# A change to a kernel

A Trainium2 kernel in Tile. Each change is traced through the code before it is run; then its result is given, and at the end why.

## The inputs

From the reference program:

~~~python
D_MODEL = 1024
BATCH = 1
SEQ = 1024
DEPTH = 1
S5_WIDTH = D_MODEL // 2
S5_GROUP = 16
S5_GROUPS = S5_WIDTH // S5_GROUP
S5_STATE = 64
ATTN_HEADS = 8
HEAD_DIM = 64
ATTN_WIDTH = ATTN_HEADS * HEAD_DIM
Q_BLOCK = 128
FFN_HIDDEN = int(math.ceil(8 * D_MODEL / 3 / 256)) * 256
N_ADA = 6
RMS_EPS = 1e-6
IN_SIZES = (S5_WIDTH, ATTN_WIDTH, ATTN_WIDTH, ATTN_WIDTH, D_MODEL, D_MODEL)
IN_SPLITS = tuple(int(s) for s in np.cumsum(IN_SIZES)[:-1])
IN_WIDTH = int(sum(IN_SIZES))
kernel_name = "hybrid_s5_stickbreaking_adaln_block"
_drawn_inputs = setup_inputs
def setup_inputs(seed: int = 0) -> dict:
    key = jax.random.key(seed)
    ks = jax.random.split(key, 26)
    f32 = jnp.float32
    D, L, G, P, GS = D_MODEL, DEPTH, S5_GROUPS, S5_STATE, S5_GROUP
    def nrm(k, shape, s):
        return jax.random.normal(k, shape, f32) * s
    return {
        "x": nrm(ks[0], (BATCH, SEQ, D), 1.0),
        "c": nrm(ks[1], (BATCH, D), 1.0),
        "w_ada": nrm(ks[2], (L, D, N_ADA * D), 0.1 * D ** -0.5),
        "b_ada": nrm(ks[3], (L, N_ADA * D), 0.1),
        "norm1_g": 1.0 + nrm(ks[4], (L, D), 0.01),
        "w_in": nrm(ks[5], (L, D, IN_WIDTH), D ** -0.5),
        "lam_re": -0.5 + nrm(ks[6], (L, G, P), 0.01),
        "lam_im": jnp.pi * jnp.arange(P, dtype=f32)[None, None, :] + nrm(ks[7], (L, G, P), 0.01),
        "log_dt": jax.random.uniform(ks[8], (L, G), f32, math.log(1e-3), math.log(1e-1)),
        "b_re": nrm(ks[9], (L, G, P, GS), (2.0 * GS) ** -0.5),
        "b_im": nrm(ks[10], (L, G, P, GS), (2.0 * GS) ** -0.5),
        "c_re": nrm(ks[11], (L, G, GS, P), (2.0 * P) ** -0.5),
        "c_im": nrm(ks[12], (L, G, GS, P), (2.0 * P) ** -0.5),
        "d_skip": nrm(ks[13], (L, G, GS), 1.0),
        "w_glu": nrm(ks[14], (L, S5_WIDTH, S5_WIDTH), S5_WIDTH ** -0.5),
        "b_glu": nrm(ks[15], (L, S5_WIDTH), 0.02),
        "w_a": nrm(ks[16], (L, S5_WIDTH, D), S5_WIDTH ** -0.5),
        "w_b": nrm(ks[17], (L, ATTN_WIDTH, D), ATTN_WIDTH ** -0.5),
        "w_o": nrm(ks[18], (L, D, D), D ** -0.5),
        "norm2_g": 1.0 + nrm(ks[19], (L, D), 0.01),
        "w_ffn_gate": nrm(ks[20], (L, D, FFN_HIDDEN), D ** -0.5),
        "w_ffn_up": nrm(ks[21], (L, D, FFN_HIDDEN), D ** -0.5),
        "w_ffn_down": nrm(ks[22], (L, FFN_HIDDEN, D), FFN_HIDDEN ** -0.5),
        "norm_f_g": 1.0 + nrm(ks[23], (D,), 0.01),
    }
def setup_inputs(seed=0):
    import zlib
    import numpy as np
    out = dict(_drawn_inputs(seed))
    spreads = {}
    factors = {'norm1_g': 8.0,
     'lam_re': 64.0,
     'lam_im': 64.0,
     'log_dt': 64.0,
     'b_re': 64.0,
     'b_im': 64.0,
     'c_re': 64.0,
     'c_im': 64.0,
     'd_skip': 2.8,
     'w_glu': 8.0,
     'b_glu': 64.0,
     'norm2_g': 32.291,
     'norm_f_g': 32.829}
    for name, (base, spread) in spreads.items():
        noise = np.random.default_rng([zlib.crc32(name.encode()), seed]).standard_normal(out[name].shape)
        drawn = base * np.exp(spread * noise) if base else spread * noise
        out[name] = __import__('jax').numpy.asarray(drawn.astype(out[name].dtype))
    for name, factor in factors.items():
        out[name] = (out[name] * factor).astype(out[name].dtype)
    return out
~~~

## The kernel

This version passes the check below. Parts that the changes do not touch are left out, as marked.

~~~python
import math
from contextlib import ExitStack
import concourse.bass as bass
import concourse.tile as tile
from concourse import mybir
from concourse._compat import with_exitstack
from concourse.masks import make_identity
F32 = mybir.dt.float32
F32R = mybir.dt.float32r
I32 = mybir.dt.int32
AF = mybir.ActivationFunctionType
ALU = mybir.AluOpType
PSUM = bass.MemoryType.PSUM
# ... lines 14 to 22 left out
class S5:
    def __init__(self, tc, pool, work, psum, ident, lam_reT, lam_imT, log_dtT, b_re, b_im, c_re, c_im, d_skip):
        self.tc, self.nc = tc, tc.nc
        self.pool, self.work, self.psum, self.ident = pool, work, psum, ident
# ... lines 27 to 64 left out
        return self.work.tile([128, 16], F32, name="tmp", bufs=24)
    def steps(self):
        pool, work, tmp = self.pool, self.work, self.tmp
        lre, lim, ldt = self.rows
        v = self.nc.vector
        tt, ts, stt = v.tensor_tensor, v.tensor_scalar, v.scalar_tensor_tensor
        dt, ar, th, n, r = (tmp() for _ in range(5))
        self.vexp(dt, ldt, tmp)
        tt(ar, lre, dt, ALU.mult)
# ... lines 74 to 79 stand in the diff
            for k in (TP1, TP2, TP3):
                stt(th, n, -k, th, ALU.mult, ALU.add)
        reduce(n, th)
        yield
        names = ("ang", "an", "aw", "sa", "ca")
        ang, an, w, s, c = (work.tile([128, 16, 8], F32, name=k, bufs=1) for k in names)
        v.tensor_copy(ang[:, :, 0], th)
        for k in range(7):
            ts(ang[:, :, k + 1], th, 8.0 * 2 ** k, None, ALU.mult)
        reduce(an, ang)
        ph = ang
        ts(ph, ang, 0.5, None, ALU.mult)
        tt(w, ph, ph, ALU.mult)
        yield
        ts(s, w, 1.0 / math.factorial(13), None, ALU.mult)
# ... lines 95 to 100 stand in the diff
        ts(c, c, 1.0, None, ALU.add)
        yield
        s2 = an
        self.wr = wr = pool.tile([128, 16, 8], F32, name="wr")
        self.wi = wi = pool.tile([128, 16, 8], F32, name="wi")
        tt(s2, s, s, ALU.mult)
        ts(wr, s2, -2.0, 1.0, ALU.mult, ALU.add)
        stt(wi, s, 2.0, c, ALU.mult, ALU.mult)
        s2, cn, sn = s2[:, :, 0], wr[:, :, 0], wi[:, :, 0]
        self.lpr = lpr = pool.tile([128, 16, 9], F32, name="lpr")
        self.lpi = lpi = pool.tile([128, 16, 9], F32, name="lpi")
        t1 = work.tile([128, 16, 9], F32, name="lpt1", bufs=1)
        t2 = work.tile([128, 16, 9], F32, name="lpt2", bufs=1)
        v.memset(lpr[:, :, 0:1], 1.0)
        v.memset(lpi[:, :, 0:1], 0.0)
        tt(lpr[:, :, 1], r, cn, ALU.mult)
        tt(lpi[:, :, 1], r, sn, ALU.mult)
        for a in (1, 2, 4):
            b = [128, 16, a]
            self.cmul(v, lpr[:, :, a + 1:2 * a + 1], lpi[:, :, a + 1:2 * a + 1],
                      lpr[:, :, 1:a + 1], lpi[:, :, 1:a + 1],
                      lpr[:, :, a:a + 1].broadcast_to(b), lpi[:, :, a:a + 1].broadcast_to(b),
# ... lines 123 to 127 left out
        yield
        nr, d, zr, zi, q = tmp(), tmp(), tmp(), tmp(), tmp()
        ni = lpi[:, :, 1]
        tt(q, r, s2, ALU.mult)
        stt(nr, q, -2.0, r, ALU.mult, ALU.add)
        ts(nr, nr, -1.0, None, ALU.add)
# ... lines 134 to 146 left out
        yield
    def load(self):
# ... lines 149 to 151 left out
        nc.sync.dma_start(out=self.br, in_=b_re.rearrange("o (r g) p i -> (o g p) r i", g=2))
        nc.sync.dma_start(out=self.bi, in_=b_im.rearrange("o (r g) p i -> (o g p) r i", g=2))
        self.cl = []
        for srcs in ((c_re, c_im), (c_im, c_re)):
            cl = work.tile([128, 4, 2, 64], F32, name="cl", bufs=2)
            for k, src in enumerate(srcs):
                nc.sync.dma_start(out=cl[:, :, k], in_=src.rearrange("o (t g) i p -> (o g i) t p", t=4))
            self.cl.append(cl)
        self.dsk = pool.tile([32, 16], F32, name="dsk")
# ... lines 161 to 168 stand in the diff
        self.bbi = bbi = pool.tile([128, 16, 16], F32, name="bbi")
        sh = [128, 16, 16]
        self.cmul(v, bbr, bbi, br, bi, zr.unsqueeze(2).broadcast_to(sh), zi.unsqueeze(2).broadcast_to(sh), t1, t2)
        self.bst = bst = pool.tile([128, 16, 2, 16], F32, name="bst")
        self.A = A = pool.tile([128, 16, 2, 9], F32, name="A")
        self.B = B = pool.tile([128, 16, 2, 9], F32, name="B")
# ... lines 175 to 186 stand in the diff
            ps = self.psum.tile([128, 512], F32, name="tp")
            for t in range(4):
                nc.tensor.transpose(ps[:, 128 * t:128 * t + 128], cl[:, t].rearrange("p a b -> p (a b)"), self.ident)
            nc.scalar.copy(dst.rearrange("p g i -> p (g i)"), ps)
        self.dT = pool.tile([16, 32], F32, name="dT")
        ps = self.psum.tile([128, 512], F32, name="tp")
        nc.tensor.transpose(ps[0:16, 0:32], self.dsk, self.ident[0:32, 0:32])
        nc.vector.tensor_copy(self.dT, ps[0:16, 0:32])
    def phases(self):
# ... lines 196 to 207 left out
    def inject(self, m):
        nc, work, v = self.nc, self.work, self.nc.vector
        r0 = slice(4 * m, 4 * m + 4)
        er, ei = (work.tile([128, 4, 8, 16], F32, name="e", bufs=2) for _ in range(2))
        p1, p2 = (work.tile([128, 4, 4, 16], F32, name=k, bufs=1) for k in ("p1", "p2"))
        nc.scalar.copy(er[:, :, 7], self.bbr[:, r0])
        nc.scalar.copy(ei[:, :, 7], self.bbi[:, r0])
        for n in (1, 2, 4):
            src, dst = slice(8 - n, 8), slice(8 - 2 * n, 8 - n)
            sh = [128, 4, n, 16]
            self.cmul(v, er[:, :, dst], ei[:, :, dst], er[:, :, src], ei[:, :, src],
                      self.lpr[:, r0, n:n + 1].unsqueeze(3).broadcast_to(sh),
                      self.lpi[:, r0, n:n + 1].unsqueeze(3).broadcast_to(sh),
                      p1[:, :, :n], p2[:, :, :n])
        inj = work.tile([128, 2, 4, 128], F32, name="inj")
        for k, e in ((0, er), (1, ei)):
            ps = self.psum.tile([128, 512], F32, name="s5a")
            for r in range(4):
                nc.tensor.transpose(ps[:, 128 * r:128 * r + 128], e[:, r].rearrange("p j i -> p (j i)"), self.ident)
            nc.scalar.copy(inj[:, k].rearrange("p r q -> p (r q)"), ps)
        self.inj = inj
    def outputs(self, m):
        nc, work = self.nc, self.work
        v, gp = nc.vector, nc.gpsimd
        g0 = slice(8 * m, 8 * m + 8)
        o = work.tile([128, 8, 9, 16], F32, name="o")
        A = self.A.rearrange("p r g e -> p (r g) e")
        B = self.B.rearrange("p r g e -> p (r g) e")
        for h in range(2):
# ... lines 237 to 242 left out
            v.tensor_tensor(ot, cs, B[:, gs].unsqueeze(3).broadcast_to(sh), ALU.mult)
            v.tensor_tensor(os, cb, A[:, gs].unsqueeze(3).broadcast_to(sh), ALU.mult)
            v.tensor_tensor(os, os, ot, ALU.add)
        rt = work.tile([16, 8, 128], F32, name="rt", bufs=1)
        bst = self.bst.rearrange("p r g i -> p (r g) i")
        for h in range(2):
            ps = self.psum.tile([128, 512], F32, name="s5a")
            for q in range(4):
                g = 4 * h + q
                nc.tensor.matmul(ps[0:16, 128 * q:128 * q + 128], lhsT=bst[:, 8 * m + g],
                                 rhs=o[:, g, 0:8].rearrange("p e i -> p (e i)"), start=True, stop=True)
            nc.scalar.copy(rt[:, 4 * h:4 * h + 4].rearrange("p g q -> p (g q)"), ps[0:16])
        dd = work.tile([16, 8, 16], F32, name="dd", bufs=1)
        sh = [16, 8, 16]
        v.tensor_tensor(dd, self.ident[0:16, 0:16].unsqueeze(1).broadcast_to(sh),
                        self.dT[:, g0].unsqueeze(2).broadcast_to(sh), ALU.mult)
        v.tensor_tensor(rt[:, :, 0:16], rt[:, :, 0:16], dd, ALU.add)
        tz = work.tile([128, 8, 128], F32, name="tz")
        gp.memset(tz, 0.0)
        for j in range(8):
            eng = nc.sync if j % 2 else nc.scalar
            eng.dma_start(out=tz[16 * j:16 * j + 16, :, 16 * j:128], in_=rt[:, :, 0:128 - 16 * j])
        self.o, self.tz = o, tz
    def run(self, m, u_src, y_dst, more):
# ... lines 267 to 309 left out
        for hf in range(2):
# ... lines 311 to 317 left out
            nc.scalar.copy(y[:, 4 * hf:4 * hf + 4].rearrange("p g c -> p (g c)"), p)
# ... lines 319 to 323 left out
P = 128
KT = 8
# ... lines 326 to 330 left out
GB = 2
# ... lines 332 to 353 left out
    def tile(self, shape, dtype, name=None):
        pool, tag, *bufs = self.pools[self.n % len(self.pools)]
        self.n += 1
        return pool.tile(shape, dtype, name=tag, bufs=bufs[0] if bufs else None)
class Again:
    def __init__(self, tiles):
        self.tiles, self.n = tiles, 0
    def tile(self):
        self.n += 1
        return self.tiles[self.n % len(self.tiles)]
# ... lines 364 to 366 left out
class Block:
    def __init__(self, tc, ins, out):
        self.tc, self.nc = tc, tc.nc
        self.i, self.out = ins, out
        self.turn = self.turn4 = 0
    def pool(self, name, bufs=1, space=None, side="left"):
# ... lines 373 to 375 left out
    def weight(self, src, scale=None, lo_eng=None, hi_eng=None, first=None, ring=None):
# ... lines 377 to 384 left out
        if scale is not None:
            sv = st.rearrange("p (a b) -> p a b", b=src.shape[-1]) if len(src.shape) == 3 else st
            nc.gpsimd.tensor_tensor(sv, sv, scale, ALU.mult)
        if hi_eng is None:
            nc.scalar.copy(h, st)
# ... lines 390 to 393 left out
    def next_ring(self):
        self.turn += 1
        return self.wring[(self.turn - 1) % len(self.wring)]
    def operand(self, a, b=None, op=None, tiles=None, add=None, lo=None, stage=None):
# ... lines 398 to 406 left out
        nc.scalar.copy(h, a)
        self.last_lo = (lo or nc.vector).tensor_tensor(l, a, h.bitcast(F32), ALU.subtract)
        return h, l
    def rstd(self, pool, ss, n):
        nc = self.nc
        v, y, a = (pool.tile([P, n], F32, name=x) for x in ("rv", "ry", "ra"))
        nc.vector.tensor_scalar(v, ss, 1.0 / 1024.0, 1e-6, ALU.mult, ALU.add)
        self.after(nc.scalar.activation(y, v, AF.Ln), self.fence)
        nc.scalar.activation(y, y, AF.Exp, scale=-0.5)
        nc.vector.tensor_tensor(a, y, y, ALU.mult)
        nc.vector.tensor_tensor(a, a, v, ALU.mult)
        nc.vector.tensor_scalar(a, a, -0.5, 1.5, ALU.mult, ALU.add)
        nc.vector.tensor_tensor(y, y, a, ALU.mult)
        return y
    def rstd_s(self, ss, y, h, b=None):
        act = self.nc.scalar.activation
        b, bh = b or (self.eps[:, 0:1], self.eps[:, 1:2])
        self.after(act(y, ss, AF.Ln, bias=b, scale=1.0 / 1024.0), self.fence)
        self.root = act(y, y, AF.Exp, scale=-0.5)
        act(h, ss, AF.Identity, bias=bh, scale=-0.5 / 1024.0)
        self.nc.scalar.mul(h, h, y)
        act(h, h, AF.Identity, bias=self.eps[:, 2:3], scale=y)
        self.nc.scalar.mul(y, y, h)
        return y
    def rstd_p(self, ss, y, h, b=None):
        act, ts = self.nc.scalar.activation, self.nc.gpsimd.tensor_scalar
        b, bh = b or (self.eps[:, 0:1], self.eps[:, 1:2])
        act(y, ss, AF.Ln, bias=b, scale=1.0 / 1024.0)
        act(y, y, AF.Exp, scale=-0.5)
        ts(h, ss, -0.5 / 1024.0, bh, ALU.mult, ALU.add)
        ts(h, h, y, y, ALU.mult, ALU.mult)
        ts(y, h, 1.5, y, ALU.add, ALU.mult)
# ... lines 439 to 447 left out
    def consts(self, const):
        nc, i = self.nc, self.i
        self.cond = const.tile([P, KT], F32, name="cond")
        nc.sync.dma_start(out=self.cond, in_=i["c"].rearrange("o (p k) -> (o p) k", k=KT))
        nc.scalar.activation(self.cond, self.cond, AF.Silu)
        self.exp_ln()
        self.ident = const.tile([P, P], F32, name="ident")
        make_identity(nc, self.ident)
        self.ones_r = const.tile([P, P], F32R, name="ones")
        nc.vector.tensor_scalar(self.ones_r, self.ident, 0.0, 1.0, ALU.mult, ALU.add)
        self.ones = self.ones_r.bitcast(F32)
    def rows(self, const):
        nc, i = self.nc, self.i
        self.rows_ = rows = const.tile([P, P], F32, name="rows")
        self.ld = ld = const.tile([16, 2], F32, name="ld")
# ... lines 463 to 468 left out
    def small(self, const, pp):
        nc, rows = self.nc, self.rows_
        nc.vector.tensor_copy(rows[0:16].rearrange("p (a b) -> p a b", a=2), self.ld.unsqueeze(2).broadcast_to([16, 2, 64]))
        self.cols = const.tile([P, P], F32, name="cols")
        ps = pp.tile([P, 512], F32, name="mm")
        nc.tensor.transpose(ps[:, 0:P], rows, self.ident)
        nc.vector.tensor_copy(self.cols, ps[:, 0:P])
    def start(self, const, up, s5p):
        nc, i = self.nc, self.i
        E = mybir.EngineType
        ss = const.tile([P, KT], F32, name="ss1")
        x_v = i["x"].rearrange("o (t p) d -> p (o t) d", p=P)
        w_v = i["w_ada"].rearrange("o (p k) n -> (o p) k n", k=KT)
        u_v = i["w_in"][0].rearrange("(k p) n -> p k n", p=P)
        self.hT = [[self.PA.tile([P, 2, 512], F32R, name="pa") for _ in range(KT)], []]
        with self.pool("s0", 1, side="right") as sp, self.pool("s0a", 1, side="right") as ap, self.pool("s5t", 1, side="right") as st, \
                self.pool("s0p", 1, PSUM) as pp, self.pool("s0t", 2, PSUM) as tp, self.pool("s0x", 1, PSUM) as xp, self.pool("s0m", 2, PSUM) as mp, \
                self.tc.manual_schedule(engines={E.PE, E.Activation, E.DVE, E.Pool, E.SP}):
            x = [None] * KT
            ps = pp.tile([P, 2, KT], F32, name="adap")
            mod = const.tile([P, 2, KT], F32, name="mod1")
            G = const.tile([P, KT], F32, name="G1")
            ws, us, ada, turned = [None] * 4, [None] * 4, {}, {}
            def load(h):
                for t in range(4 * h, 4 * h + 4):
                    x[t] = sp.tile([P, 1024], F32, name="x", bufs=KT)
                    nc.sync.dma_start(out=x[t], in_=x_v[:, t])
            def u_load(a):
                self.turn += 1
                ring = self.wring[a] if a < 3 else (ap, "u3h", "u3l", self.wring[0][3], "ws", 2)
                pool, ht, lt, spool, stag, sbufs = ring
                w = spool.tile([P, 1024], F32, name=stag, bufs=sbufs)
                nc.sync.dma_start(out=w.rearrange("p (k n) -> p k n", n=512), in_=u_v[:, 2 * a:2 * a + 2, 0:512])
                us[a] = w, pool.tile([P, 1024], F32R, name=ht), pool.tile([P, 1024], F32R, name=lt)
            def u_split(a):
                w, h, l = us[a]
                nc.scalar.copy(h, w)
                nc.vector.tensor_tensor(l, w, h.bitcast(F32), ALU.subtract)
                ws[a] = self.w3((h, l), 512)
            def ada_load(g):
                ada[g] = []
                for q in range(2):
                    for a in range(2):
                        w = self.PB.tile([P, 4, 256], F32, name="pb")
                        n = 1024 * q + 256 * g
                        self.last_ada = nc.sync.dma_start(out=w, in_=w_v[:, 4 * a:4 * a + 4, n:n + 256])
                        ada[g].append(w)
            def ada_products(g):
                t = xp.tile([P, 512], F32, name="mm")
                for q in range(2):
                    for k in range(KT):
                        self.ada_mm(t[:, 256 * q:256 * q + 256], k, ada[g][2 * q + k // 4][:, k % 4])
                ada[g] = ap.tile([P, 512], F32, name="acc", bufs=2)
                nc.scalar.copy(ada[g], t)
            def ada_sums(g):
                for q in range(2):
                    for j in range(2):
                        c = 256 * q + P * j
                        nc.tensor.matmul(ps[:, q, 2 * g + j:2 * g + j + 1], lhsT=ada[g][:, c:c + P], rhs=self.ones[:, 0:1], start=True, stop=True)
                s = slice(2 * g, 2 * g + 2)
# ... lines 529 to 559 stand in the diff
                    for m in ms:
                        for n, (a, b) in enumerate(((0, 0), (1, 0), (0, 1))):
                            nc.tensor.matmul(acc[m], lhsT=ws[k // 2][a][:, k % 2, P * m:P * m + P], rhs=self.hT[h][k][:, b], start=k + n == 0, stop=k + n == KT + 1)
            def store(h, m):
                u = up.tile([P, 8, 64], F32, name="us", bufs=4)
                self.upin = (nc.vector.tensor_copy if m % 2 else nc.scalar.copy)(u, acc[m].rearrange("p (c j) -> p j c", j=8))
# ... lines 566 to 589 stand in the diff
                modulate(0, k)
                modulate(0, k + 1)
# ... lines 592 to 622 stand in the diff
                    modulate(1, 1)
# ... lines 624 to 642 stand in the diff
        n = kts * 3
        j = 0
        for k in range(kts):
            for a, b in PRODUCTS:
                self.nc.tensor.matmul(ps, lhsT=w[a][:, k], rhs=act[h][k][:, b], start=(j == 0), stop=(j == n - 1))
                j += 1
    def w3(self, w, n=P):
        return [t.rearrange("p (k n) -> p k n", n=n) for t in w]
    def u_weight(self, a, ring=None):
        src = self.i["w_in"][0].rearrange("(k p) n -> p k n", p=P)[:, 2 * a:2 * a + 2, 0:512]
        return self.w3(self.weight(src, lo_eng=self.nc.gpsimd, ring=ring), 512)
    def v_proj(self, vp):
        nc = self.nc
        src = self.i["w_in"][0].rearrange("(k p) n -> p k n", p=P)
        for c in range(2):
            ws = [self.w3(self.weight(src[:, 4 * a:4 * a + 4, 1536 + 256 * c:1792 + 256 * c], first=self.last_ada), 256) for a in range(2)]
            for t in range(KT):
                ps = self.mm.tile([P, 512], F32, name="mm")
                j = 0
                for k in range(KT):
# ... lines 663 to 667 left out
                (nc.vector.tensor_copy if t % 2 else nc.scalar.copy)(v, ps[:, 0:256])
                nc.sync.dma_start(out=self.vD[P * t:P * t + P, 256 * c:256 * c + 256], in_=v)
    def gate(self, g, m, gp, first=None, ring=None, mm=None):
        nc = self.nc
        w = self.w3(self.weight(self.in_cols(2048 + 1024 * g + P * m), first=first, ring=ring, hi_eng=g and nc.gpsimd or None, lo_eng=g and nc.gpsimd or None))
        for h in range(2):
            ps = (mm or self.mm).tile([P, 512], F32, name="mm")
            self.project(ps, w, h, self.hT)
            st = gp.tile([P, 512], F32, name="gst")
            if h:
                nc.vector.tensor_copy(st, ps)
            else:
                nc.scalar.copy(st, ps)
            nc.sync.dma_start(out=self.gD[g, P * m:P * m + P, 512 * h:512 * h + 512], in_=st)
    def qk_proj(self, hp, qp, kp, first):
        nc = self.nc
        q, k = qp.tile([P, 1024], F32, name="q"), kp.tile([P, 1024], F32, name="k")
        for c0, t in ((512, q), (1024, k)):
            w = self.w3(self.weight(self.in_cols(c0 + P * hp), first=first, lo_eng=nc.gpsimd, ring=self.wring[0]))
            for h in range(2):
                ps = self.mm.tile([P, 512], F32, name="mm")
                self.project(ps, w, h, self.hT)
                s = slice(512 * h, 512 * h + 512)
                if t is q:
                    nc.scalar.activation(t[:, s], ps, AF.Copy, scale=0.125)
# ... lines 693 to 709 left out
    def fillers(self, qk, qp, kp, gp):
# ... lines 711 to 720 left out
        for j, (n, i) in enumerate(jobs):
# ... lines 722 to 726 left out
            for h in range(2):
                s = slice(512 * h, 512 * h + 512)
                ps = self.mm.tile([P, 512], F32, name="mm")
                c = 0
                for k in range(KT):
                    for a, b in PRODUCTS:
                        self.pinned(ps, lhsT=loaded[j][a][:, k], rhs=self.hT[h][k][:, b], start=c == 0, stop=c == 23)
                        c += 1
                        if c == 24:
                            if n == "q":
                                nc.scalar.activation(t[:, s], ps, AF.Copy, scale=0.125)
                            elif n == "k":
                                nc.vector.tensor_copy(t[:, s], ps)
                            else:
                                st = gp.tile([P, 512], F32, name="gst")
                                (nc.vector.tensor_copy if h else nc.scalar.copy)(st, ps)
                                nc.sync.dma_start(out=self.gD[1, P * i:P * i + P, s], in_=st)
                        yield
    def scores(self, u, qk, work):
# ... lines 746 to 764 left out
        else:
            nc.scalar.copy(a, z)
        nc.scalar.activation(st, a, AF.Abs)
        nc.scalar.activation(st, st, AF.Exp, scale=-1.0)
        nc.scalar.activation(st, st, AF.Ln, bias=1.0)
# ... lines 770 to 772 left out
    def sums(self, u, work):
# ... lines 774 to 776 left out
        r = self.accp.tile([P, 2, 512], F32, name="acc")
# ... lines 778 to 787 left out
        if kb:
            g.row = self.rows.tile()
            nc.scalar.copy(g.row[0:1, :, c], r[0:1, :, fs])
# ... lines 791 to 795 left out
    def values(self, u, out):
# ... lines 797 to 801 left out
        if kb == 0:
            self.nc.scalar.copy(out[:, 512 * u.Q:512 * u.Q + 512], g.av)
    def attention(self, qk, qp, kp, vp, op, gp, work):
# ... lines 805 to 807 left out
        for n in range(RWB):
            t = work.tile([P, 2, 512], F32R, name=f"row{n}")
            nc.vector.tensor_scalar(t.rearrange("p a (b c) -> p (a b) c", c=P), self.ident.unsqueeze(1).broadcast_to([P, 8, P]), 0.0, None, ALU.mult)
# ... lines 811 to 817 left out
        fill = self.fillers(qk, qp, kp, gp)
        def some(n):
            for _ in range(n):
                next(fill, None)
        V = None
        for i in range(-LOOK, len(units) + 1):
# ... lines 824 to 826 left out
            if i > 0:
                u = units[i - 1]
                if u.group.av is None:
                    if u.Q == 0:
                        V = vp.tile([P, KT, P], F32, name="V")
# ... lines 832 to 834 left out
                    u.group.av = self.avp.tile([P, 512], F32, name="mm")
# ... lines 836 to 844 left out
    def ada_rest(self, n, ap, first, bufs=ARB):
        nc, i = self.nc, self.i
        w_v = i["w_ada"].rearrange("o (p k) n -> (o p) k n", k=KT)
        acc = ap.tile([P, 512], F32, name="acc")
        for k in range(0, KT, AK):
            w = ap.tile([P, AK, 512], F32, name="aw", bufs=bufs)
            self.after(nc.sync.dma_start(out=w, in_=w_v[:, k:k + AK, 512 * n:512 * n + 512]), first)
            for j in range(AK):
                cj = self.cond[:, k + j:k + j + 1]
                if k + j == 0:
                    nc.vector.tensor_scalar(acc, w[:, j], cj, None, ALU.mult)
                else:
                    nc.vector.scalar_tensor_tensor(acc, w[:, j], cj, acc, ALU.mult, ALU.add)
        nc.sync.dma_start(out=self.aD[:, n - 4], in_=acc)
# ... lines 859 to 871 left out
    def ada_cols(self, const, tp, pp):
        nc = self.nc
        ps = pp.tile([P, 512], F32, name="pa")
        for a in range(2):
            t = tp.tile([P, 1024], F32, name="ac")
            nc.sync.dma_start(out=t.rearrange("p (a b) -> p a b", a=2), in_=self.aD[:, 2 + 2 * a:4 + 2 * a])
            for k in range(KT):
                nc.tensor.matmul(ps[:, 8 * a + k:8 * a + k + 1], lhsT=t[:, P * k:P * k + P], rhs=self.ones[:, 0:1], start=True, stop=True)
        self.mod2 = const.tile([P, 16], F32, name="mod2")
        self.G2 = const.tile([P, KT], F32, name="G2")
        nc.vector.tensor_tensor(self.mod2, ps[:, 0:16], self.cols[:, 88:104], ALU.add)
        nc.vector.scalar_tensor_tensor(self.G2, self.mod2[:, 8:16], 1.0, self.cols[:, 56:64], ALU.add, ALU.mult)
    def split(self, hi, lo, src, eng=None):
        self.nc.scalar.copy(hi, src)
        (eng or self.nc.vector).tensor_tensor(lo, src, hi.bitcast(F32), ALU.subtract)
    def glu(self, yp_, y2p, tp):
# ... lines 888 to 899 left out
        for c in range(2):
            w = self.w3(self.weight(src[:, :, 256 * c:256 * c + 256]), 256)
            for m in (2 * c, 2 * c + 1):
                wm = [t[:, :, P * (m % 2):P * (m % 2) + P] for t in w]
                for h in range(2):
                    s = slice(512 * h, 512 * h + 512)
                    ps = self.mm.tile([P, 512], F32, name="mm")
                    self.project(ps, wm, h, self.halves(yp), 4)
                    sg = tp.tile([P, 512], F32, name="sg", bufs=3)
                    self.sig = nc.scalar.activation(sg, ps, AF.Sigmoid, bias=self.cols[:, 112 + m:113 + m])
# ... lines 910 to 913 left out
    def branch_a(self, y2p, tp, ap):
        nc, i = self.nc, self.i
        src = i["w_a"][0].rearrange("(k p) n -> p k n", p=P)
        for c in range(4):
# ... lines 918 to 920 left out
            for m in (2 * c, 2 * c + 1):
                for h in range(2):
# ... lines 923 to 926 left out
                    ps = self.mm.tile([P, 512], F32, name="mm")
# ... lines 928 to 931 left out
    def branch_b(self, ops, const, tp, pa, spare, g1):
        nc, i = self.nc, self.i
        mg = [[pool.tile([P, 2, 512], F32R, name=n) for _ in range(KT)] for pool, n in ((self.PA, "pa"), (self.PB, "pb"))]
        src = i["w_b"][0].rearrange("(k p) n -> p k n", p=P)
        ws = [self.w3(self.weight(src[:, :, 0:256]), 256)]
        for c in range(4):
            if c == 1:
                self.ada_row(g1, 0, tp, pa, ("ac", "pa"))
            if c == 2:
                self.ada_cols(const, tp, pa)
# ... lines 942 to 965 left out
    def pieces(self, i, a, b, pool, tag, stage=None):
        out = []
        for j in range(2):
            flat = lambda t: t.rearrange("p a b -> p (a b)")
            tiles = tuple(pool.tile([P, 1024], F32R, name=tag) for _ in range(2))
            out.append(self.operand(flat(a[j]), b and flat(b[j]), SIGN_B[i], tiles, self.nc.vector, self.nc.vector, stage))
        return lambda p, k: out[k // 2][p][:, 512 * (k % 2):512 * (k % 2) + 512]
    def wo_product(self, ps, t, ks, mg, ws):
        for k in ks:
            for j, (a, b) in enumerate(PRODUCTS):
                self.nc.tensor.matmul(ps, lhsT=mg[t // 4][k][:, a, P * (t % 4):P * (t % 4) + P], rhs=ws[k // 2][b][:, k % 2],
                                      start=k + j == 0, stop=k + j == KT + 1)
    def attend_out(self, mg, g1, const, tp, pp, tpp):
        nc, i = self.nc, self.i
        mod, G = self.mod2, self.G2
        self.eps = const.tile([P, 19], F32, name="eps")
# ... lines 982 to 986 left out
        for c in range(2):
            cs = slice(512 * c, 512 * c + 512)
            gc = g1[:, cs].unsqueeze(1).broadcast_to([P, 2, 512])
            ws = [self.w3(self.weight(src[:, 2 * a:2 * a + 2, cs], scale=gc), 512) for a in range(4)]
            for t in range(KT if c == 0 else 0):
# ... lines 992 to 994 left out
            for t in range(KT):
                if c or t > 3:
                    ps[t] = pp.tile([P, 512], F32, name="wo")
                    self.wo_product(ps[t], t, range(KT), mg, ws)
                elif t == 0:
                    for tt in range(4):
                        ps[tt] = tpp.tile([P, 512], F32, name="tq")
                    for k in range(KT):
# ... lines 1003 to 1008 left out
                if t % 4 == 0:
                    f = [[self.F.tile([P, 2, 512], F32, name=f"f{y}") for _ in range(2)] for y in range(2)]
                xh = self.rp.tile([P, 1024], F32, name="row") if t % 4 == 3 else tp.tile([P, 1024], F32, name="xh")
                xhs.append(xh)
                ss = const.tile([P, 1], F32, name="ss2", bufs=2)
                nc.scalar.activation(xh, x1[t], AF.Square, accum_out=ss)
                r = self.rstd_s(ss, *(const.tile([P, 1], F32, name=n, bufs=2) for n in ("r2", "h2")))
                nc.scalar.mul(xh, x1[t], r)
                if t % 2 == 0:
                    continue
                for k in range(0, KT, 2):
                    q = tpp.tile([P, 512], F32, name="tq").rearrange("p (k t) -> p k t", k=2)
                    s = slice(P * (t % 4 - 1), P * (t % 4 - 1) + 256)
                    for kk in range(2):
                        for tt in range(2):
                            nc.tensor.transpose(q[:, kk, P * tt:P * tt + P], xhs[t - 1 + tt][:, P * (k + kk):P * (k + kk) + P], self.ident)
                        o = f[k // 4][k % 4 // 2][:, kk, s]
                        G_, m_ = G[:, k + kk:k + kk + 1], mod[:, k + kk:k + kk + 1]
                        if kk:
                            nc.vector.tensor_scalar(o, q[:, kk], G_, m_, ALU.mult, ALU.add)
                        else:
                            nc.scalar.activation(o, q[:, kk], AF.Identity, bias=m_, scale=G_)
                if t == 3:
                    b11, b21 = f
                    self.B = {2: self.pieces(2, b11, None, self.PA, "pa")}
# ... lines 1034 to 1036 left out
    def ffn(self, const, tp):
# ... lines 1038 to 1041 left out
        for j in range(10):
# ... lines 1043 to 1046 left out
            elif j % 2 and j < 2 * STEPS[0]:
                rows = [tp.tile([P, 1024], F32, name="ft") for _ in range(2)]
# ... lines 1049 to 1056 left out
        self.down(const, tp, g2)
    def plain(self, pair, wv):
# ... lines 1059 to 1068 left out
        parts = self.B[2], self.b21
        us = [self.X.tile([P, 1024], F32, name="x1") for _ in range(2)]
        for h in range(2):
            if h:
                parts = self.pieces(2, b12, None, self.PB, "pb"), self.pieces(5, b22, None, self.PB, "pb")
                self.B[5] = parts[1]
            for x in range(2):
                ps = [self.banks.tile([P, 512], F32) for _ in range(2)]
# ... lines 1077 to 1088 left out
    def gate_up(self, pair, wv, tp):
        nc = self.nc
        A = {}
        for x, y in ((1, 0), (1, 1), (0, 0), (0, 1)):
            t = A[x, y] = self.W.tile([P, 2, 4, P], F32, name="wb")
            for q in range(2):
                nc.sync.dma_start(out=t[:, q], in_=wv[q][:, 4 * y:4 * y + 4, 256 * pair + P * x:256 * pair + P * x + P])
        C = [[self.F.tile([P, 1024], F32, name="f1") for _ in range(2)] for _ in range(2)]
        M = [{}, {}]
        flat = lambda t: t.rearrange("p q k n -> p (q k n)")
        for n, i in enumerate(ORDER):
            if i not in self.B:
# ... lines 1101 to 1103 left out
                self.B[i] = self.pieces(i, u, v, pool, tag, Turns((tp, "ft")))
            a, b = TERMS_A[i]
            w = self.operand(flat(A[a]), b and flat(A[b]), SIGN_A[i], None, *(nc.vector if pair == 0 or (i, e) in AENG else nc.gpsimd for e in range(2)))
# ... lines 1107 to 1125 left out
    def seven(self, ps, w, q, i):
        j = 0
        for k in range(4):
            for x, y in PRODUCTS:
                self.nc.tensor.matmul(ps, lhsT=w[x][:, q, k], rhs=self.B[i](y, k), start=(j == 0), stop=(j == 11))
                j += 1
    def combine(self, i, m, c):
        tt = self.nc.vector.tensor_tensor
        if i == 2:
            self.nc.scalar.copy(c[3], m[2])
        elif i == 4:
            tt(c[2], m[4], c[3], ALU.add)
        elif i == 5:
            self.nc.scalar.copy(c[1], m[5])
# ... lines 1140 to 1173 left out
    def down(self, const, tp, g2):
# ... lines 1175 to 1179 left out
        self.turn = 0
        acc = {}
        for i in (4, 5, 7, 2, 3, 1, 6):
            pool, tag = (self.PB, "pb") if i in (4, 5, 7) else (self.X, "x1")
            acc[i] = [pool.tile([P, 2, 512], F32, name=tag) for _ in range(2)]
            if i in FROM:
                x, y = FROM[i]
                for a in range(2):
                    nc.sync.dma_start(out=acc[i][a], in_=self.cD[:, 2 * a:2 * a + 2] if i == 7 else
                                      x_v[:, 4 * x + 2 * a:4 * x + 2 * a + 2, 512 * y:512 * y + 512])
        def tiles():
            pool, ht, lt = ring[self.turn % len(ring)][0:3]
            self.turn += 1
# ... lines 1193 to 1202 left out
        def closing(n):
            for t in range(4):
                for o, a, op in CLOSE.get(n, ()):
                    o, a = (acc[z][t // 2][:, t % 2] for z in (o, a))
# ... lines 1207 to 1209 left out
        for s, np_ in enumerate(STEPS):
# ... lines 1211 to 1213 left out
            for n, i in enumerate(ORDER if s else FIRST):
# ... lines 1215 to 1232 left out
                for t in range(4):
# ... lines 1234 to 1239 left out
                    m = {z: acc[z][t // 2][:, t % 2] for z in acc}
                    if s == 0 and i not in FROM:
                        (nc.scalar.copy if (n * 4 + t) % 2 else nc.vector.tensor_copy)(m[i], ps)
# ... lines 1243 to 1249 left out
        def close(t, row, ss):
            if t == ROWS[-1]:
                r = self.rstd_p(ss[:, 1:2], small[:, t, 2:3], small[:, t, 3:4], (small[:, t, 4:5], small[:, t, 5:6]))
                nc.scalar.mul(row[:, L], row[:, L], r)
# ... lines 1254 to 1257 left out
            r = (self.rstd_p if t < 4 else self.rstd_s)(ss[:, 0:1], small[:, t, 2:3], small[:, t, 3:4])
            nc.vector.scalar_tensor_tensor(row, row, r, gf, ALU.mult, ALU.mult)
            nc.sync.dma_start(out=out[:, t], in_=row)
        small = const.tile([P, KT, 6], F32, name="ss3")
        last = None
        for t in ROWS:
            ss = small[:, t, 0:2]
            row = self.PA.tile([P, 1024], F32, name="pa")
            sq = tp.tile([P, 1024], F32, name="ft")
            for c in range(2):
# ... lines 1268 to 1274 left out
                nc.vector.tensor_tensor(row[:, cs], ps, acc[((7, 5), (2, 6))[t // 4][c]][t % 4 // 2][:, t % 2], ALU.add)
                if t == ROWS[-1]:
                    nc.scalar.activation(sq[:, cs], row[:, cs], AF.Square, accum_out=ss[:, c:c + 1])
                    if c == 0:
                        for n, f in ((4, 1.0), (5, -0.5)):
                            nc.gpsimd.tensor_scalar(small[:, t, n:n + 1], ss[:, 0:1], f / 1024.0, self.eps[:, n - 4:n - 3], ALU.mult, ALU.add)
# ... lines 1281 to 1283 left out
            if t != ROWS[-1]:
                nc.scalar.activation(sq, row, AF.Square, accum_out=ss[:, 0:1])
            last = (t, row, ss)
        close(*last)
    def run(self):
        tc, nc, i = self.tc, self.nc, self.i
        with ExitStack() as es:
# ... lines 1291 to 1297 left out
            self.cD = dram.tile([P, KT // 2, 512], F32, name="cD")
# ... lines 1299 to 1301 left out
            const = es.enter_context(self.pool("const"))
# ... lines 1303 to 1306 left out
            self.PA = es.enter_context(self.pool("pa", KT))
            self.PB = es.enter_context(self.pool("pb", KT))
            mm = es.enter_context(self.pool("mm", 1, PSUM))
            mg_ = es.enter_context(self.pool("mg", 1, PSUM))
            with ExitStack():
                self.mm = Turns((mm, "mm"), (mg_, "mm"))
                self.consts(const)
                gps = ExitStack()
                gp = gps.enter_context(self.pool("g", GB, side="right"))
                with self.pool("us", 1, side="right") as up, self.pool("s5", 1, side="right") as pool:
                    self.start(const, up, pool)
                    with self.pool("s5w", 1, side="right") as work, self.pool("vs", 2, side="right") as vp, \
                            self.pool("ar", 1, side="right") as ap, self.pool("s5p", 2, PSUM) as psum, \
                            self.pool("mx", 2, PSUM) as mx:
                        s5 = self.s5
# ... lines 1322 to 1412 left out
~~~

## The check

Each version is built for the chip and then run in the instruction-level simulator with its race detector on. The run must end, and the outputs must be finite and agree with the reference within bounds. A version can fail by a data race, a semaphore race, a deadlock, NaN or inf, wrong values, a read of memory that it has not written, or a refusal by the build. The simulator fills memory that was never written with NaN and refuses most reads of bytes that still belong to an earlier tile. Tile gives a tile its slot at its first write; tiles of one tag take their slots in the order in which the code first writes them, while other ready work may be reordered; a deadlock over slots is found when the kernel is built.

## Change 1, to the kernel above

~~~diff
--- before.py
+++ after.py
@@ -74,6 +74,7 @@
         tt(th, lim, dt, ALU.mult)
         yield
         self.vexp(r, ar, tmp)
+        yield
         def reduce(n, th):
             ts(n, th, 1.0 / (2 * math.pi), MAGIC, ALU.mult, ALU.add)
             ts(n, n, -MAGIC, None, ALU.add)
@@ -95,6 +96,7 @@
         for k in (11, 9, 7, 5, 3):
             stt(s, s, (-1) ** (k // 2) / math.factorial(k), w, ALU.add, ALU.mult)
         stt(s, s, 1.0, ph, ALU.add, ALU.mult)
+        yield
         ts(c, w, -1.0 / math.factorial(14), None, ALU.mult)
         for k in (12, 10, 8, 6, 4, 2):
             stt(c, c, (-1) ** (k // 2) / math.factorial(k), w, ALU.add, ALU.mult)
@@ -161,8 +163,7 @@
         nc.sync.dma_start(out=self.dsk, in_=d_skip.rearrange("o g i -> (o g) i"))
     def matrices(self):
         nc, pool, work = self.nc, self.pool, self.work
-        v = nc.vector
-        ts = v.tensor_scalar
+        v, gp = nc.vector, nc.gpsimd
         br, bi, zr, zi, lpr, lpi = self.br, self.bi, self.zr, self.zi, self.lpr, self.lpi
         t1, t2 = (work.tile([128, 16, 16], F32, name=k, bufs=1) for k in ("bt1", "bt2"))
         self.bbr = bbr = pool.tile([128, 16, 16], F32, name="bbr")
@@ -175,12 +176,14 @@
         for g in range(2):
             h = slice(64 * g, 64 * g + 64)
             lo, hi = slice(0, 64), slice(64, 128)
-            v.tensor_copy(bst[lo, :, g], bbr[h])
-            v.tensor_copy(bst[hi, :, g], bbi[h])
-            v.tensor_copy(A[lo, :, g], lpr[h])
-            ts(A[hi, :, g], lpr[h], -1.0, None, ALU.mult)
-            ts(B[lo, :, g], lpi[h], -1.0, None, ALU.mult)
-            ts(B[hi, :, g], lpi[h], -1.0, None, ALU.mult)
+            gp.tensor_copy(A[lo, :, g], lpr[h])
+            gp.tensor_scalar(A[hi, :, g], lpr[h], -1.0, None, ALU.mult)
+            gp.tensor_scalar(B[lo, :, g], lpi[h], -1.0, None, ALU.mult)
+            gp.tensor_scalar(B[hi, :, g], lpi[h], -1.0, None, ALU.mult)
+            gp.tensor_copy(bst[lo, :, g], bbr[h])
+            gp.tensor_copy(bst[hi, :, g], bbi[h])
+    def turned(self):
+        nc, pool = self.nc, self.pool
         self.C = pool.tile([128, 32, 16], F32, name="C")
         self.Cs = pool.tile([128, 32, 16], F32, name="Cs")
         for cl, dst in zip(self.cl, (self.C, self.Cs)):
@@ -529,31 +532,34 @@
                 b = self.cols[:, 64:80].rearrange("p (q k) -> p q k", q=2)
                 nc.vector.tensor_tensor(mod[:, :, s], ps[:, :, s], b[:, :, s], ALU.add)
                 nc.vector.scalar_tensor_tensor(G[:, s], mod[:, 1, s], 1.0, self.cols[:, 48 + 2 * g:50 + 2 * g], ALU.add, ALU.mult)
-            def squares(h):
-                for t in range(4 * h, 4 * h + 4):
-                    if t % 2:
-                        sq = ap.tile([P, 1024], F32, name="sqv")
-                        nc.vector.scalar_tensor_tensor(sq, x[t], 1.0, x[t], ALU.mult, ALU.mult, accum_out=ss[:, t:t + 1])
-                    else:
-                        sq = ap.tile([P, 1024], F32, name="sqa")
-                        nc.scalar.activation(sq, x[t], AF.Square, accum_out=ss[:, t:t + 1])
-            def scale(h):
-                r = self.rstd(const, ss[:, 4 * h:4 * h + 4], 4)
-                for t in range(4):
-                    xt, rt = x[4 * h + t], r[:, t:t + 1]
-                    if t == 0:
-                        nc.scalar.mul(xt, xt, rt)
-                    else:
-                        nc.vector.tensor_scalar(xt, xt, rt, None, ALU.mult)
+            def square(t, act):
+                sq = ap.tile([P, 1024], F32, name="sqa" if act else "sqv")
+                if act:
+                    nc.scalar.activation(sq, x[t], AF.Square, accum_out=ss[:, t:t + 1])
+                else:
+                    nc.vector.scalar_tensor_tensor(sq, x[t], 1.0, x[t], ALU.mult, ALU.mult, accum_out=ss[:, t:t + 1])
+            def scale(r, t):
+                if t % 4 == 0:
+                    nc.scalar.mul(x[t], x[t], r[:, t % 4:t % 4 + 1])
+                else:
+                    nc.vector.tensor_scalar(x[t], x[t], r[:, t % 4:t % 4 + 1], None, ALU.mult)
+            def idle(n):
+                q = tp.tile([P, 512], F32, name="tp")
+                for _ in range(n):
+                    nc.tensor.transpose(q[:, 0:P], self.ident, self.ident)
             def turn(h, k):
                 q = turned[h, k] = tp.tile([P, 512], F32, name="tp")
                 for t in range(4):
                     nc.tensor.transpose(q[:, P * t:P * t + P], x[4 * h + t][:, P * k:P * k + P], self.ident)
             def modulate(h, k):
                 t, q = self.hT[h][k], turned[h, k]
-                nc.scalar.activation(t[:, 0], q, AF.Identity, bias=mod[:, 0, k:k + 1], scale=G[:, k:k + 1])
                 f = ap.tile([P, 512], F32, name="hf", bufs=2)
-                nc.vector.tensor_scalar(f, q, G[:, k:k + 1], mod[:, 0, k:k + 1], ALU.mult, ALU.add)
+                if h == 0 and k % 2 == 0:
+                    nc.scalar.activation(t[:, 0], q, AF.Identity, bias=mod[:, 0, k:k + 1], scale=G[:, k:k + 1])
+                    nc.vector.tensor_scalar(f, q, G[:, k:k + 1], mod[:, 0, k:k + 1], ALU.mult, ALU.add)
+                else:
+                    nc.scalar.activation(f, q, AF.Identity, bias=mod[:, 0, k:k + 1], scale=G[:, k:k + 1])
+                    nc.scalar.copy(t[:, 0], f)
                 nc.vector.tensor_tensor(t[:, 1], f, t[:, 0].bitcast(F32), ALU.subtract)
             def product(h, ks, ms):
                 for k in ks:
@@ -566,24 +572,29 @@
                 nc.sync.dma_start(out=self.uD[P * m:P * m + P, :, 64 * h:64 * h + 64], in_=u)
             self.rows(const)
             load(0)
+            ada_load(0)
             u_load(0)
-            ada_load(0)
+            ada_load(1)
             u_load(1)
-            ada_load(1)
             self.cond32 = ap.tile([P, KT, 32], F32, name="cond32")
             nc.vector.tensor_scalar(self.cond32, self.cond.unsqueeze(2).broadcast_to([P, KT, 32]), 1.0 / 32.0, None, ALU.mult)
-            squares(0)
-            scale(0)
+            idle(60)
+            for t in range(4):
+                square(t, t % 2 == 0)
+            r = self.rstd(const, ss[:, 0:4], 4)
+            for t in range(4):
+                scale(r, t)
             turn(0, 0)
             turn(0, 1)
-            u_split(0)
             self.small(const, xp)
             ada_products(0)
+            u_split(0)
             self.s5 = s5 = S5(self.tc, s5p, st, tp, self.ident, self.cols[:, 16:32], self.cols[:, 32:48], self.cols[:, 0:16],
                               *(i[n] for n in ("b_re", "b_im", "c_re", "c_im", "d_skip")))
             steps = s5.steps()
-            next(steps)
+            idle(5)
             ada_sums(0)
+            idle(14)
             acc = [(self.mm, mp)[m // 2].tile([P, 512], F32, name="mm") for m in range(4)]
             for g in range(4):
                 k = 2 * g
@@ -592,31 +603,40 @@
                 if g < 3:
                     u_split(g + 1)
                 if g == 0:
+                    ada_load(2)
                     u_load(2)
-                    ada_load(2)
-                    u_load(3)
                     load(1)
                 if g == 1:
                     ada_load(3)
-                if g == 2:
-                    squares(1)
-                    scale(1)
+                    u_load(3)
                 if g == 3:
                     break
+                if g == 2:
+                    square(4, True)
+                    square(5, False)
                 product(0, (k,), (0, 1))
                 ada_products(g + 1)
                 turn(0, k + 2)
                 product(0, (k,), (2, 3))
                 turn(0, k + 3)
-                next(steps)
+                if g < 2:
+                    next(steps)
+                if g == 1:
+                    next(steps)
+                if g == 2:
+                    square(6, True)
+                    square(7, True)
+                    r = self.rstd(const, ss[:, 4:8], 4)
+                    scale(r, 5)
                 ada_sums(g + 1)
                 product(0, (k + 1,), range(4))
+            for t in (4, 6, 7):
+                scale(r, t)
             s5.load()
             self.hT[1] = [self.PB.tile([P, 2, 512], F32R, name="pb") for _ in range(KT)]
             product(0, (6,), range(4))
             turn(1, 0)
             modulate(1, 0)
-            next(steps)
             for m in range(4):
                 if m == 2:
                     turn(1, 1)
@@ -624,19 +644,19 @@
                 product(0, (7,), (m,))
                 store(0, m)
             acc = [xp.tile([P, 512], F32, name="mm")] + [(self.mm, self.mm, mp)[m].tile([P, 512], F32, name="mm") for m in range(3)]
-            for k in range(4):
+            for k in range(6):
                 turn(1, k + 2)
                 product(1, (k,), range(4))
                 modulate(1, k + 2)
-                if k == 0:
+                if k < 5:
                     next(steps)
-            for k in (6, 7):
-                turn(1, k)
-                modulate(1, k)
-            s5.matrices()
+                else:
+                    s5.matrices()
             for m in range(4):
-                product(1, range(4, KT), (m,))
+                product(1, (6, 7), (m,))
                 store(1, m)
+                if m == 1:
+                    s5.turned()
     def in_cols(self, c0):
         return self.i["w_in"][0].rearrange("(k p) n -> p k n", p=P)[:, :, c0:c0 + P]
     def project(self, ps, w, h, act, kts=KT):
~~~

### Trace

1. The hunks, in order.
   - `steps`: one more `yield` after `self.vexp(r, ar, tmp)`.
   - `steps`: one more `yield` between the `s` and `c` polynomials.
   - `matrices`: six copies or scalings into `A`, `B`, `bst` go from VectorE to GpSimd. The transposes move into a new method `turned`.
   - `squares`/`scale` become per-tile `square(t, act)` and `scale(r, t)`. `idle(n)` is new and takes a PSUM tile, tag "tp", from pool "s0t". `modulate` changes how `t[:, 0]` and `f` are written.
   - Before the loop: the load order changes, `idle(60)` comes before the squares, `u_split(0)` moves, and `idle(5)` and `idle(14)` stand around `ada_sums(0)`. The first `next(steps)` goes.
   - The g loop: loads, second-half squares, rstd and scales are redistributed.
   - The second half: six k trips with steps, `matrices` at the last one, products of k 6 and 7, and `turned` at m == 1.

2. Generator count. The old printed yields are: after `th`, after `reduce(n, th)`, before `ts(s, w, ...)`, after `c`, before `nr, d, zr, zi, q`, and the final one, which is 6. The old calls are 1 + 3 (g = 0, 1, 2) + 1 + 1 = 6, so the counts agree. The new yields are 8. The new calls are 1 at g=0, 2 at g=1, 0 at g=2, and 5 at k=0..4, which is 8. The last one finishes `zr`, `zi`, and k=5 then calls `matrices`. Does any `next` raise StopIteration, or does `matrices` come early? Neither happens; 8 equals 8.

3. `matrices` on GpSimd. All operands are `pool` tiles in SBUF: `lpr`, `lpi`, `bbr`, `bbi`, `A`, `B`, `bst`. GpSimd has no PSUM port, and none is used here. `ts` is removed, and the printed remainder uses `v.` or `gp.`. `A` and `B` read `lpr`, `lpi` that VectorE wrote, and Tile supplies that semaphore. The Trainium skill warns of stale reads when a Pool instruction reads what another core wrote in the preceding Pool instruction. Here no Pool instruction reads another's output: `A`, `B` and `bst` are only written. `turned` needs `self.cl`, `self.psum`, `self.ident` and `self.dsk`, and all exist after `s5.load()`. It binds `nc, pool` and uses `self.psum`. Closed.

4. `modulate`. In the other branch ScalarE writes `f` from PSUM, copies it to `t[:, 0]` as F32R, and VectorE then subtracts. `f` is written before both reads. Both branches read `turned[h, k]` and need `mod` and `G`. Closed.

5. Squares and scales. At g=2 `square(4..7)` fills `ss[:, 4:8]` before `rstd` reads it. `scale(r, 5)` and then `for t in (4, 6, 7)` cover all four tiles once, before `turn(1, 0)`. The names `rv`, `ry`, `ra` have one buffer by the pool's count, and the first `r` was last read by the scales of t 0..3, earlier in the text. `load(1)` at g=0 precedes `square(4)`. Closed.

6. Load order. "pb" has KT = 8 buffers and one `ada_load` takes 4. Loads 0 and 1 fill it. `ada_load(2)` at g=0 needs group 0's weights read, and `ada_products(0)` stands before the loop. `ada_load(3)` at g=1 needs group 1's, read by `ada_products(1)` at g=0. For the staging tag "ws", `u_load(3)` at g=1 comes after `u_split(0)` before the loop and `u_split(1)` in g=0. No load waits for work written behind itself in these lines.

7. Second half. `acc` products run k 0..5, then `(6, 7)`. `start` holds at k=0, n=0, and `stop` at k + n == 9, so k=7, n=2. At k=5, `turn(1, 7)` and `modulate(1, 7)` precede `product(1, (6, 7), ...)`. At each trip one fresh "tp" tile is taken while all older ones have had their `modulate`. `turned` takes three "tp" tiles after that, each evacuated by a copy. Closed.

8. `idle` and the slots. `self.pool("s0t", 2, PSUM) as tp` gives tag "tp" two slots. `idle` writes `q = tp.tile([P, 512], F32, name="tp")`, the same tag as `turn`. First writes in order before the loop:
   - T1: `idle(60)`, no reader, free after its own transposes.
   - T2: `turn(0, 0)`.
   - T3: `turn(0, 1)`, which can take T1's slot.
   - T4: `idle(5)`.
   - T5: `idle(14)`.
   
   `self.small(const, xp)` and `ada_products` use `xp`, so they take no "tp" slot. Who frees T2 or T3 before T4? Their readers are `modulate(0, 0)` and `modulate(0, 1)`, printed inside `for g in range(4)`, after both idles.

9. Can `modulate(0, 0)` run ahead of T4 anyway, since it is on ScalarE and VectorE? It reads `mod[:, 0, k:k + 1]` and `G[:, k:k + 1]`. Those come from `tensor_tensor(mod[:, :, s], ps[:, :, s], ...)`, whose `ps` is written by the ones matmuls of `ada_sums(0)`. Those matmuls are on TensorE, and the text puts `idle(5)` directly before `ada_sums(0)`.

10. Can TensorE pass over `idle(5)`? The block runs under `self.tc.manual_schedule(engines={E.PE, E.Activation, E.DVE, E.Pool, E.SP})`, so E.PE is among the engines whose order is the written one, as the name and the interleaved text imply. The Trainium skill states that matmuls start and complete in program order on TensorE; only LDWEIGHTS may be pulled ahead. A blocked transpose of `idle(5)` therefore holds `ada_sums(0)`.
    The cycle is: `idle(5)` waits for the slot of T2; T2 waits for `modulate(0, 0)`; that waits for `mod`; `mod` waits for `ada_sums(0)`; `ada_sums(0)` waits behind `idle(5)`.

11. Did the earlier code have it? There, "tp" tiles went T(0,0), T(0,1), then in trip g=0 both `modulate` calls, then `turn(0, 2)`: never a third live tile. The new lines are the only ones that ask for a third. Raising the count is not possible unseen either: s0p 1, s0t 2, s0x 1, s0m 2, mm 1, mg 1 make 8 banks, all of PSUM. Even if `idle(5)` were passed, `idle(14)` would want another slot before the first `modulate`.

12. Weighing. Steps 2 to 7 close. The slot cycle of steps 8 to 10 depends on no timing, only on written order, and is found when slots are allotted at build. The one reservation is that the body of `manual_schedule` is not printed; if TensorE work could be reordered, `ada_sums(0)` might slip ahead. The forecast is a deadlock over the "tp" slots, met first at `idle(5)`.

Verdict before the run: it deadlocks (chance of passing: 6 in 100).

### Result

The version deadlocked.

~~~text
DeadlockException: Deadlock detected!
Tile tp_306 (needed by I-307, InstMatmult from kernel.py::549) is waiting for a slot of tag 'tp' (without tag= or offset=, a tile's tag is its name) of pool 's0t' (bufs=2); all of that tag's slots are held by tp_270, tp_275.
Tile pb_464 (needed by I-465, InstDMACopy from kernel.py::517) is waiting for a slot of tag 'pb' (without tag= or offset=, a tile's tag is its name) of pool 'pb' (bufs=8); all of that tag's slots are held by pb_173, pb_175, pb_177, pb_179, pb_347, pb_349, pb_351, pb_353.
If the tiles on a line above must be live at the same time, raise bufs= for their tag or give some of them another tag.
  line 1428, in kernel: with _tile.TileContext(nc, schedule_with_timeline_sim=True) as tc:
~~~

## Trying a fix

Steps 8 to 10 found it: tp_306 is the tile of `idle(5)`, and tp_270 and tp_275 are those of `turn(0, 0)` and `turn(0, 1)`. The pb_464 line only follows from it. `idle(5)` needs a slot that can come free without work written behind it on TensorE; "mm" of `mp` is unused until `acc`.

~~~diff
--- before.py
+++ after.py
@@ -545,5 +545,5 @@
                     nc.vector.tensor_scalar(x[t], x[t], r[:, t % 4:t % 4 + 1], None, ALU.mult)
             def idle(n):
-                q = tp.tile([P, 512], F32, name="tp")
+                q = mp.tile([P, 512], F32, name="mm")
                 for _ in range(n):
                     nc.tensor.transpose(q[:, 0:P], self.ident, self.ident)
~~~

All three idle tiles finish before `acc[2]` and `acc[3]` take the two "mm" slots of `mp`, so nothing waits backwards and `tp` never holds a third live tile. Shape and bank count stay the same. `ada_load(3)` then waits only for `ada_products(1)`, one trip earlier. The risk left is a second fault that the deadlock hid, in the moved steps, the GpSimd copies or the late `turned`; recounting their slots and yields shows none. Chance of passing: 88 in 100.

The patched version passed the check.

The run confirms that no slot deadlock remains and that the moved steps, GpSimd copies and late `turned` pass together; it tests none alone, and the patched version was not run on a chip. The patch cures the fault: every idle transpose stays at its written place. It gives up no part of the change. The idles now precede the "mm" tiles of `acc[2]` and `acc[3]`, which TensorE's written order gives anyway.

## Why change 1 failed

The rule comes from the message, together with the code's order: a tile waits while its tag's `bufs` slots are all held, so at least one of those slots must come free without work that stands behind the waiting tile's first write on the same in-order engine. Before the change, both `modulate` calls of trip g=0 stood ahead of the third "tp" tile.

On a chip. The build stops while the instructions are being ordered, so no program exists and nothing reaches a chip.

The trace in hindsight. The forecast was right, and steps 8 to 10 decided it.

One sentence of step 11 does not hold as a second fault. Were `idle(5)` out of the way, `ada_sums(0)` would run ahead of `idle(14)`, and `modulate(0, 0)` on ScalarE and VectorE could then free a slot for `idle(14)`, since its text position after `idle(14)` does not put it behind TensorE work. The forecast does not rest on that sentence.

Step 10 rested on a guess about `manual_schedule`, whose body is not printed; the deadlock bears out that TensorE kept the written order. Step 2's yield count rests partly on left-out lines of `steps`; the patched version keeps the same calls and passes. Step 6's loads do appear in the message, but only blocked behind I-307, as its account of who frees group 1 allows. Step 11's eight banks recount as 1 + 2 + 1 + 2 + 1 + 1.

To carry over. When filler work on an in-order engine takes a tile from a shared tag, count the live tiles of that tag at that point. If they hold every slot, check that at least one of them can be released without work written behind the filler on the same engine, whether directly or through other engines.
